# A change to a kernel

A Trainium2 kernel in Tile. Each change is traced through the code before it is run; then its result is given, and at the end why.

## The reference

~~~python
import jax, jax.numpy as jnp
from jax import lax
import numpy as np
D_MODEL = 1024
BATCH = 1
SEQ = 512
DEPTH = 2
N_MIXERS = 2
FOURIER_GROUPS = 4
FOURIER_GROUP_DIM = D_MODEL // FOURIER_GROUPS
RET_HEADS = 4
RET_QK_DIM = D_MODEL // RET_HEADS
RET_V_DIM = 2 * RET_QK_DIM
RET_CHUNK = 128
ROPE_BASE = 10000.0
D_FF = -(-8 * D_MODEL // (3 * 256)) * 256
EPS = 1e-6
kernel_name = "hybrid_fourier_retention_adaln_encoder"
def rmsnorm(x, g):
    xf = x.astype(jnp.float32)
    y = xf * lax.rsqrt(jnp.mean(xf * xf, axis=-1, keepdims=True) + EPS)
    return (y * g.astype(jnp.float32)).astype(x.dtype)
def modulate(h, shift, scale):
    return h * (1.0 + scale[:, None, :]) + shift[:, None, :]
def fourier_mixer(h, w_o):
    B, S, D = h.shape
    hg = h.astype(jnp.float32).reshape(B, S, FOURIER_GROUPS, FOURIER_GROUP_DIM)
    f = jnp.fft.fftn(hg, axes=(1, 3), norm="ortho").real.astype(h.dtype)
    return f.reshape(B, S, D) @ w_o
def rotary(x, pos):
    half = x.shape[-1] // 2
    inv_freq = ROPE_BASE ** (-jnp.arange(half, dtype=jnp.float32) / half)
    ang = pos[:, None] * inv_freq[None, :]
    cos, sin = jnp.cos(ang), jnp.sin(ang)
    x1, x2 = x[..., :half], x[..., half:]
    return jnp.concatenate([x1 * cos - x2 * sin, x1 * sin + x2 * cos], axis=-1)
def chunk_retention(q, k, v, log_gamma, inclusive):
    B, H, S, dk = q.shape
    dv = v.shape[-1]
    C = RET_CHUNK
    N = S // C
    to_chunks = lambda a: jnp.moveaxis(a.reshape(B, H, N, C, a.shape[-1]), 2, 0)
    qc, kc, vc = to_chunks(q), to_chunks(k), to_chunks(v)
    t = jnp.arange(C)
    diff = t[:, None] - t[None, :]
    mask = (diff >= 0) if inclusive else (diff > 0)
    lg = log_gamma.astype(jnp.float32)[:, None, None]
    dmask = jnp.where(mask, jnp.exp(jnp.where(mask, diff, 0).astype(jnp.float32) * lg), 0.0)
    tf = t.astype(jnp.float32)[None, :, None]
    q_decay = jnp.exp((tf + 1.0) * lg)
    k_decay = jnp.exp((C - 1.0 - tf) * lg)
    chunk_decay = jnp.exp(C * lg)
    def step(R, xs):
        qb, kb, vb = xs
        scores = jnp.einsum('bhtd,bhsd->bhts', qb, kb) * dmask
        inner = jnp.einsum('bhts,bhsv->bhtv', scores, vb)
        cross = jnp.einsum('bhtd,bhdv->bhtv', qb, R) * q_decay
        R = R * chunk_decay + jnp.einsum('bhsd,bhsv->bhdv', kb * k_decay, vb)
        return R, inner + cross
    R0 = jnp.zeros((B, H, dk, dv), jnp.float32)
    _, out = lax.scan(step, R0, (qc, kc, vc))
    return jnp.moveaxis(out, 0, 2).reshape(B, H, S, dv)
def retention_mixer(h, w_in, w_out, log_g_fwd, log_g_bwd):
    B, S, _ = h.shape
    H, dk, dv = RET_HEADS, RET_QK_DIM, RET_V_DIM
    proj = h @ w_in
    q, k, v, g = jnp.split(proj, [H * dk, 2 * H * dk, 2 * H * dk + H * dv], axis=-1)
    heads = lambda a, d: a.astype(jnp.float32).reshape(B, S, H, d).transpose(0, 2, 1, 3)
    pos = jnp.arange(S, dtype=jnp.float32)
    q = rotary(heads(q, dk), pos)
    k = rotary(heads(k, dk), pos) * (dk ** -0.5)
    v = heads(v, dv)
    y_fwd = chunk_retention(q, k, v, log_g_fwd, True)
    flip = lambda a: jnp.flip(a, axis=2)
    y_bwd = flip(chunk_retention(flip(q), flip(k), flip(v), log_g_bwd, False))
    y = y_fwd + y_bwd
    mu = jnp.mean(y, axis=-1, keepdims=True)
    var = jnp.mean(jnp.square(y - mu), axis=-1, keepdims=True)
    y = (y - mu) * lax.rsqrt(var + EPS)
    y = y.transpose(0, 2, 1, 3).reshape(B, S, H * dv).astype(h.dtype)
    return (jax.nn.silu(g) * y) @ w_out
def swiglu(h, w_in, w_out):
    gate, up = jnp.split(h @ w_in, 2, axis=-1)
    return (jax.nn.silu(gate) * up) @ w_out
def setup_inputs(seed: int = 0) -> dict:
    key = jax.random.key(seed)
    ks = jax.random.split(key, 14)
    D, F = D_MODEL, D_FF
    n_four = len(range(0, DEPTH, N_MIXERS))
    n_ret = len(range(1, DEPTH, N_MIXERS))
    ret_in_w = 2 * RET_HEADS * RET_QK_DIM + 2 * RET_HEADS * RET_V_DIM
    ret_v_w = RET_HEADS * RET_V_DIM
    nrm = lambda k, shape, s: jax.random.normal(k, shape, jnp.float32) * s
    return {
        "x": nrm(ks[0], (BATCH, SEQ, D), 1.0),
        "c": nrm(ks[1], (BATCH, D), 1.0),
        "w_ada": nrm(ks[2], (DEPTH, D, 6 * D), 0.5 * D ** -0.5),
        "b_ada": nrm(ks[3], (DEPTH, 6 * D), 0.01),
        "norm_mix_g": 1.0 + nrm(ks[4], (DEPTH, D), 0.02),
        "norm_ffn_g": 1.0 + nrm(ks[5], (DEPTH, D), 0.02),
        "w_fourier_out": nrm(ks[6], (n_four, D, D), D ** -0.5),
        "w_ret_in": nrm(ks[7], (n_ret, D, ret_in_w), D ** -0.5),
        "w_ret_out": nrm(ks[8], (n_ret, ret_v_w, D), ret_v_w ** -0.5),
        "w_ffn_in": nrm(ks[9], (DEPTH, D, 2 * F), D ** -0.5),
        "w_ffn_out": nrm(ks[10], (DEPTH, F, D), F ** -0.5),
        "final_norm_g": 1.0 + nrm(ks[11], (D,), 0.02),
        "w_ada_final": nrm(ks[12], (D, 2 * D), 0.5 * D ** -0.5),
        "b_ada_final": nrm(ks[13], (2 * D,), 0.01),
    }
def reference(x, c, w_ada, b_ada, norm_mix_g, norm_ffn_g, w_fourier_out, w_ret_in, w_ret_out,
              w_ffn_in, w_ffn_out, final_norm_g, w_ada_final, b_ada_final):
    hidx = jnp.arange(RET_HEADS, dtype=jnp.float32)
    log_g_fwd = jnp.log1p(-jnp.exp2(-5.0 - hidx))
    log_g_bwd = jnp.flip(log_g_fwd)
    c_act = jax.nn.silu(c)
    for i in range(DEPTH):
        mod = c_act @ w_ada[i] + b_ada[i]
        sh1, sc1, g1, sh2, sc2, g2 = jnp.split(mod, 6, axis=-1)
        h = modulate(rmsnorm(x, norm_mix_g[i]), sh1, sc1)
        j = i // N_MIXERS
        if i % N_MIXERS == 0:
            m = fourier_mixer(h, w_fourier_out[j])
        else:
            m = retention_mixer(h, w_ret_in[j], w_ret_out[j], log_g_fwd, log_g_bwd)
        x = x + g1[:, None, :] * m
        h = modulate(rmsnorm(x, norm_ffn_g[i]), sh2, sc2)
        x = x + g2[:, None, :] * swiglu(h, w_ffn_in[i], w_ffn_out[i])
    shf, scf = jnp.split(c_act @ w_ada_final + b_ada_final, 2, axis=-1)
    return modulate(rmsnorm(x, final_norm_g), shf, scf)
_drawn_inputs = setup_inputs
def setup_inputs(seed=0):
    import zlib
    import numpy as np
    out = dict(_drawn_inputs(seed))
    spreads = {}
    factors = {'b_ada': 3.445,
     'norm_mix_g': 6.683,
     'norm_ffn_g': 6.915,
     'final_norm_g': 2.977,
     'b_ada_final': 4.284}
    for name, (base, spread) in spreads.items():
        noise = np.random.default_rng([zlib.crc32(name.encode()), seed]).standard_normal(out[name].shape)
        drawn = base * np.exp(spread * noise) if base else spread * noise
        out[name] = __import__('jax').numpy.asarray(drawn.astype(out[name].dtype))
    for name, factor in factors.items():
        out[name] = (out[name] * factor).astype(out[name].dtype)
    return out
~~~

## The kernel

This version passes the check below. Parts that the changes do not touch are left out, as marked.

~~~python
import math
import numpy as np
import concourse.bass as bass
import concourse.tile as tile
from concourse import mybir
from concourse._compat import with_exitstack
from concourse.masks import make_identity
F32 = mybir.dt.float32
F32R = mybir.dt.float32r
I32 = mybir.dt.int32
AF = mybir.ActivationFunctionType
ALU = mybir.AluOpType
P = 128
D = 1024
S = 512
DEPTH = 2
H = 4
DK = 256
DV = 512
FF = 2816
EPS = 1e-6
NT = S // P
ND = D // P
UNITS = FF // 256
SCALES = [(0, 1), (0, 4), (1, 1), (1, 4), (2, 1)]
VECTORS = SCALES + [(i, ch) for i in range(DEPTH) for ch in (0, 2, 3, 5)] + [(2, 0)]
FFN_SUPER = [(0, 3), (3, 2), (5, 2), (7, 2), (9, 2)]
FFN_AFTER = {3: [0], 5: [1], 7: [2], 10: [3, 4]}
MASK_W = 896
LOOK = 4
LOADS = 4
SUMS = 2
URGENT = 500
def _plan():
    plan = {}
    def put(name, w, layer, k0, nk, c0, nc):
        plan[name] = (w, layer, k0, nk, c0, nc)
# ... lines 38 to 47 left out
        for ch in range(6):
            for q in range(ND):
                put(("ada", i, ch, q), "w_ada", i, None, None, 1024 * ch + P * q, P)
    for ch in range(2):
# ... lines 52 to 63 left out
def _packed(inputs):
# ... lines 65 to 69 left out
    for name, (w, layer, k0, nk, c0, nc) in _plan().items():
        src = inputs[w] if layer is None else inputs[w][layer]
        if k0 is None:
            b = src[:, c0 : c0 + nc].T
        else:
            b = src[k0 * P : (k0 + nk) * P, c0 : c0 + nc].reshape(nk, P, nc).transpose(1, 0, 2)
        lst = parts.setdefault(w, [])
        where[name] = (w, len(lst))
        lst.append(b.reshape(P, D))
    return {w: np.stack(v) for w, v in parts.items()}, where
def _tables():
    t = np.arange(S // 2)
    ang = 2 * np.pi * ((t[:, None] * np.arange(S // 2 + 1)[None, :]) % S) / S
    cos = np.cos(ang)
    cos[0, 1::2] = 0
    seq = np.concatenate([cos, np.zeros((S // 2, 1)), np.sin(ang)[:, : S // 2]], axis=1)
    g = D // 4
    d = np.arange(g)
    ang = 2 * np.pi * ((d[:, None] * d[None, :]) % g) / g
    scale = 1.0 / math.sqrt(S * g)
    cos = np.cos(ang) * scale
    ch = np.concatenate([cos[:, :P], cos[:, P : P + 1], cos[:, 1:P], np.sin(ang[:, :P]) * scale], axis=1)
    half = DK // 2
    f32 = np.float32
    inv = f32(10000.0) ** (-np.arange(half, dtype=f32) / f32(half))
    a = (np.arange(S, dtype=f32)[None, :] * inv.astype(f32)[:, None]).astype(np.float64)
    rot = np.concatenate([np.cos(a), np.sin(a)], axis=1)
    lgf = np.log1p(-np.exp2(-5.0 - np.arange(H)))
    lgb = lgf[::-1]
    diff = np.arange(MASK_W)[None, :] - (S - P) - np.arange(P)[:, None]
    mask = [
        np.where(diff >= 0, np.exp(np.maximum(diff, 0) * lgf[h]), np.exp(np.maximum(-diff, 0) * lgb[h])) * DK**-0.5
        for h in range(H)
    ]
    def rows(x):
        return x.reshape(-1, P, x.shape[1]).transpose(1, 0, 2).reshape(P, -1)
    return {
        "t_seq": rows(seq).astype(f32),
        "t_ch": rows(ch).astype(f32),
        "t_rot": rot.astype(f32),
        "t_mask": np.concatenate(mask, axis=1).astype(f32),
    }
class InOrder:
    def __init__(self, tc, *engines):
        self.tc, self.before = tc, dict.fromkeys(engines)
    def __enter__(self):
        self.known = len(self.tc.nc.cur_bb.bb.instructions)
    def __exit__(self, *_):
        order = mybir.DependencyInfo(mybir.DependencyClass.NoSync, mybir.DependencyReason.DATA)
        for i in self.tc.nc.cur_bb.bb.instructions[self.known :]:
            if i.engine in self.before:
                last = self.before[i.engine]
                if last is not None:
                    self.tc.add_manual_dep(i, last, order, reason="in order")
                self.before[i.engine] = i.name
@with_exitstack
def trunk(ctx, tc, A, where, out):
    nc = tc.nc
    pool = lambda name, bufs, **kw: ctx.enter_context(tc.tile_pool(name=name, bufs=bufs, **kw))
# ... lines 129 to 139 left out
    RS = -8192.0
    def ps():
        return psum.tile([P, 512], F32, name="ps")
    def t2k():
        return tmp.tile([P, 512], F32, name="t2k")
    def t4k(dtype=F32):
        return big.tile([P, D], dtype, name="t4k")
    def held(tag, dtype=F32R):
        return hpool.tile([P, D], dtype, name=tag)
    def tok(m):
        return slice(m * P, (m + 1) * P)
    def half(n):
        return slice(n * 512, (n + 1) * 512)
    def f32(ap):
        return ap.bitcast(F32)
    def k2(t):
        return t.rearrange("p (k c) -> p k c", k=2)
    def k4(t):
        return t.rearrange("p (k c) -> p k c", k=4)
    def split(dst_h, dst_l, src, low=None):
        nc.scalar.copy(out=dst_h, in_=src)
        (low or nc.vector).tensor_tensor(out=dst_l, in0=src, in1=f32(dst_h), op=ALU.subtract)
    def mm3(o, a, b, first, last, **kw):
        (ah, al), (bh, bl) = a, b
        nc.tensor.matmul(o, ah, bh, start=first, stop=False, **kw)
        nc.tensor.matmul(o, ah, bl, start=False, stop=False, **kw)
        nc.tensor.matmul(o, al, bh, start=False, stop=last, **kw)
    def rsqrt_steps(columns, ys):
        ys += [small.tile([P, 1], F32, name=f"rs_y{n}") for n in range(len(columns))]
        us = [small.tile([P, 1], F32, name=f"rs_u{n}") for n in range(len(columns))]
        every = list(zip(columns, ys, us))
        for m, y, u in every:
# ... lines 172 to 174 left out
            )
        yield
        s = 1.0
        for _ in range(3):
            for m, y, u in every:
                nc.vector.scalar_tensor_tensor(out=u, in0=y, scalar=m, in1=y, op0=ALU.mult, op1=ALU.mult)
            yield
            for m, y, u in every:
                nc.vector.scalar_tensor_tensor(
                    out=y, in0=u, scalar=-3.0 * s * s, in1=y, op0=ALU.add, op1=ALU.mult
                )
            yield
            s = -2.0 * s**3
        assert s == RS
    def rsqrt_of(columns):
        ys = []
        for _ in rsqrt_steps(columns, ys):
            pass
        return ys
    def guarded(v, scale):
        m = small.tile([P, 1], F32, name="rs_m")
        nc.vector.tensor_scalar(out=m, in0=v, scalar1=scale, scalar2=EPS, op0=ALU.mult, op1=ALU.add)
        return m
    c_act = const.tile([P, D], F32, name="c_act")
    vectors = const.tile([P, 20 * ND], F32, name="vectors")
    c_cols, gains, bias = vectors[:, 0:ND], vectors[:, ND : 6 * ND], vectors[:, 6 * ND :]
    scratch = pool("scratch", 1, space=bass.MemoryType.DRAM)
    def spot(n, dtype=F32):
        return xpool.tile([P, D], dtype, name=f"x{n}")
    x = [spot(n) for n in range(4)]
    def xt(j):
        return x[j // 2][:, half(j % 2)]
    ident = const.tile([P, P], F32, name="ident")
    warm = small.tile([P, 1], F32, name="warm")
# ... lines 209 to 211 left out
    one = const.tile([1, S // 2], F32R, name="one")
    program = []
    def add(fn, *needs):
        program.append((needs, fn))
    steps, at, fresh = [], {}, []
    state = {"step": 0, "load": 0, "piece": 0}
    loads, ready, mods, low_on, opening, wide = {}, {}, {}, {}, set(), set()
    closing, shares = [], {(0, 1): 2, (0, 0): 2, (0, 3): 4, (0, 4): 4}
    def pieces_of(step):
        if step[0] == "ada" or len(step) != 5:
            return [step]
        kind, i, u, tag, _ = step
        if (kind, i, u) in opening:
            ks = {"1": [(0, 0)], "2": [(1, 0)], "7": [(0, 1), (1, 1)]}
        else:
            ks = {"1": [(0, 0)], "2": [(1, 0), (0, 1)], "6": [(1, 1)]}
        return [(kind, i, u, k, s) for k, s in ks.get(tag, [])]
    def issue(upto):
        while state["load"] < min(upto, len(fresh)):
            name = fresh[state["load"]]
            w, n = where[name]
            if name[:3] in wide and name[4] == 1:
                t = t4k()
            elif name[:3] == ("ada", 0, 1) and name[3] >= 4:
                t = highs.tile([P, D], F32, name="high")
            elif name[:3] == ("ada", 0, 0) and name[3] < 4:
                t = lows.tile([P, D], F32, name="low")
            else:
                t = raws.tile([P, D], F32, name="raw")
            nc.sync.dma_start(out=t, in_=A[w][n])
            loads[name] = t
            state["load"] += 1
    def high_low(raw, on=None):
        h = highs.tile([P, D], F32R, name="high")
        low = lows.tile([P, D], F32R, name="low")
        split(h, low, raw, on)
        return h, low
    def use_next():
        step = steps[state["step"]]
        state["step"] += 1
        state["piece"] += len(pieces_of(step))
        issue(state["piece"] + LOADS)
        if step[0] == "ada":
            conditioning(step, loads.pop(step))
        elif len(step) == 5:
            ready[step] = combined(step)
        else:
            h, low = (k2(t) for t in high_low(loads.pop(step), low_on.get(step)))
            ready[step] = [(h[:, k, :], low[:, k, :]) for k in range(2)]
    def combined(step):
        kind, i, u, tag, _ = step
        r = lambda k, s: loads[kind, i, u, k, s]
        def minus(dst, p, q, eng=nc.gpsimd):
            eng.tensor_tensor(out=dst, in0=p, in1=q, op=ALU.subtract)
        if tag == "1":
            o = high_low(r(0, 0), low_on.get(step))
        elif tag == "2":
            o = high_low(r(1, 0), low_on.get(step))
            if (kind, i, u) not in opening:
                minus(r(0, 0), r(0, 1), r(0, 0))
        elif tag == "7":
            if (kind, i, u) in opening:
                minus(r(0, 0), r(0, 1), r(0, 0))
                minus(r(0, 1), r(1, 1), r(0, 1))
            o = high_low(loads.pop((kind, i, u, 0, 1)))
        elif tag == "6":
            t2 = comb.tile([P, D], F32, name="t2")
            minus(t2, r(1, 1), r(0, 0))
            minus(r(1, 0), r(1, 0), t2)
            o = high_low(t2, low_on.get(step))
            if (kind, i, u) not in opening:
                minus(r(0, 1), r(1, 1), r(0, 1))
        else:
            o = high_low(loads.pop((kind, i, u, *{"5": (0, 0), "3": (1, 1), "4": (1, 0)}[tag])))
        return k4(o[0]), k4(o[1])
    def settle(key, q=ND - 1):
        last = at["ada", *key, q]
        while state["step"] <= last:
            use_next()
        closed()
    def run():
        for needs, fn in program:
            if needs:
                upto = max(at[n] for n in needs) + 1 + LOOK
                while state["step"] < min(upto, len(steps)):
                    use_next()
            fn(*[ready.pop(n) for n in needs])
    def conditioning(step, t):
        _, i, ch, q = step
        n = i * 6 + ch
        if q == 0:
            mods[i, ch] = const.tile([P, ND], F32, name=f"mod{n}")
        v = mods[i, ch]
        nc.vector.scalar_tensor_tensor(
            out=t, in0=t, scalar=1.0, in1=c_act, op0=ALU.mult, op1=ALU.mult, accum_out=v[:, q : q + 1]
        )
        closed()
        size = shares.get((i, ch), ND)
        if (q + 1) % size == 0:
            closing.append((i, ch, q + 1 - size, q))
    def closed():
        if not closing:
            return
        i, ch, first, q = closing.pop()
        v = mods[i, ch][:, first : q + 1]
        cols = lambda n: slice(n * ND + first, n * ND + q + 1)
        nc.vector.tensor_tensor(out=v, in0=v, in1=bias[:, cols(VECTORS.index((i, ch)))], op=ALU.add)
        if (i, ch) in SCALES:
            nc.vector.tensor_tensor(out=v, in0=v, in1=gains[:, cols(SCALES.index((i, ch)))], op=ALU.mult)
    def part(t):
        return slice(t * 256, (t + 1) * 256)
    class Norm:
        def __init__(self, i, sc, sh):
            self.key = (i, sc), (i, sh)
            self.turned, self.mean, self.r = {}, {}, {}
            self.start()
        def sums(self, t, j):
            for c in range(2):
                if j in (0, 4, 7):
                    self.turned[t, c] = ps()
                o = self.turned[t, c]
                nc.tensor.transpose(o[:, tok(j % 4)], xt(j)[:, part(t)][:, tok(c)], ident)
                if j not in (3, 6, 7):
                    continue
                cols = slice(0 if j < 7 else 384, 512 if j != 6 else 384)
                ss = small.tile([P, 1], F32, name=f"ss{c}{j}")
                with tc.high_priority(offset=URGENT):
                    nc.scalar.activation(out=o[:, cols], in_=o[:, cols], func=AF.Square, accum_out=ss)
                    if j == 3:
                        nc.vector.tensor_scalar(out=ss, in0=ss, scalar1=1.0 / D, scalar2=EPS, op0=ALU.mult, op1=ALU.add)
                    else:
                        nc.vector.scalar_tensor_tensor(
                            out=ss, in0=ss, scalar=1.0 / D, in1=self.mean[t, c], op0=ALU.mult, op1=ALU.add
                        )
                self.mean[t, c] = ss
        def rate(self, t):
            o = ps()
            self.r[t] = o[:, 0:256]
            with tc.high_priority(offset=URGENT):
                for c, r in enumerate(rsqrt_of([self.mean[t, c] for c in range(2)])):
                    nc.tensor.transpose(o[:, tok(c)], r.broadcast_to([P, P]), ident)
        def spread(self, t, k):
            for key in self.key:
                settle(key, 4 * k + 3)
            with tc.high_priority(offset=URGENT):
                self.half(t, k)
        def scale(self, t):
            self.rate(t)
            for k in range(2):
                self.spread(t, k)
        def modulated(self, t, j, dst):
            sc, sh = (mods[k][:, j : j + 1] for k in self.key)
            nc.vector.scalar_tensor_tensor(
                out=dst, in0=xt(j)[:, part(t)], scalar=sc, in1=self.r[t], op0=ALU.mult, op1=ALU.mult
            )
            nc.scalar.activation(out=dst, in_=dst, func=AF.Identity, bias=sh)
    class Quarters(Norm):
        TAGS = {"1": 0, "2": 1, "6": 2, "3": 3, "7": 4, "5": 5, "4": 6}
        def start(self):
            self.h, self.l, self.q = {}, {}, {}
        def half(self, t, k):
# ... lines 373 to 375 left out
            def parts(tag, src):
                n = self.TAGS[tag]
                h, low = held(f"a{n}"), held(f"a{n + 7}")
                split(h, low, src)
                self.h[tag], self.l[tag] = k4(h), k4(low)
            def combine(dst, p, q, op):
                nc.vector.tensor_tensor(out=dst, in0=p, in1=q, op=op)
# ... lines 383 to 385 left out
            elif k == 0:
                a11 = self.q[0, 0]
                combine(a11, a11, q, ALU.subtract)
                parts("7", a11)
            else:
                a11, a12, a21 = (self.q.pop(n) for n in ((0, 0), (0, 1), (1, 0)))
                combine(a11, q, a11, ALU.subtract)
                parts("6", a11)
# ... lines 394 to 398 left out
        def op(self, t):
            return self.h[t], self.l[t]
    class Final(Norm):
        def start(self):
            pass
        def half(self, t, k):
            for j in range(4 * k, 4 * k + 4, 2):
                y = t2k()
                for i in range(2):
                    self.modulated(t, j + i, y[:, part(i)])
                nc.sync.dma_start(out=out[j * P : (j + 2) * P, part(t)].rearrange("(k p) t -> p k t", p=P), in_=k2(y))
    def add_gated(key, j, sl, o):
        nc.vector.scalar_tensor_tensor(
            out=xt(j)[:, sl], in0=o, scalar=mods[key][:, j : j + 1], in1=xt(j)[:, sl], op0=ALU.mult, op1=ALU.add
        )
    def out_product(a, names, key, tail, ns=range(2)):
        last = 2 * len(names[0]) - 1
        for n in ns:
            banks = []
            for i, name in enumerate(names[n]):
                def act(w, n=n, i=i, banks=banks):
                    if i == 0:
                        banks += [ps() for _ in range(4)]
                    if 2 * i + 1 == last:
                        settle(key)
                    for j in range(4):
                        for k, b in enumerate(w):
                            kt = 2 * i + k
                            mm3(banks[j], [t[:, tok(j)] for t in b], a(kt), kt == 0, kt == last)
                        if 2 * i + 1 == last:
                            add_gated(key, 4 * n + j, slice(0, S), banks[j])
                add(act, name)
                if tail:
                    tail.pop(0)()
    def out_product_last(a, names, key, following, ns=range(2)):
        w, squared = {}, []
        def act(t, n, *pieces):
            if t == 0:
                w[n] = [b for piece in pieces for b in piece]
                if n == ns[0]:
                    settle(key)
                    made["norm"] = following()
            nxt = made["norm"]
            if ns[0] == n:
                squared.extend((t, j) for j in range(4 * n))
            for c in range(4):
                j = 4 * n + c
                o = ps()[:, 0:256]
                for k, b in enumerate(w[n]):
                    first, last = k == 0, k == len(w[n]) - 1
                    b, m = [p[:, tok(c)] for p in b], [p[:, part(t)] for p in a(k)]
                    mm3(o, b, m, first, last)
                with tc.high_priority(offset=URGENT):
                    add_gated(key, j, part(t), o)
                squared.append((t, j))
                while len(squared) > SUMS:
                    nxt.sums(*squared.pop(0))
                if (t, j) == (1, 3 if ns[0] == 0 else 6):
                    nxt.rate(0)
                    nxt.spread(0, 0)
                    if ns[0] == 0:
                        nxt.spread(0, 1)
        for t in range(2):
            for n in ns:
                add(lambda *p, t=t, n=n: act(t, n, *p), *(names[n] if t == 0 else ()))
    def last_sums():
        for j in range(ND - SUMS, ND):
            made["norm"].sums(1, j)
    made = {}
    def fourier():
        hs = S // 2
        f = []
        def front():
            tab, xin, cs = [], {}, []
            nc.sync.dma_start(out=vectors, in_=A["vectors"])
            for n in range(2):
                o = ps()
                for j in range(4):
                    nc.tensor.transpose(o[:, tok(j)], c_cols[:, 4 * n + j : 4 * n + j + 1].broadcast_to([P, P]), ident)
                cs.append(o)
            for p in range(2):
                for m in (p, p + 2):
# ... lines 481 to 483 left out
                nc.sync.dma_start(out=t, in_=A["t_seq"][:, p * (S + 2) : (p + 1) * (S + 2)])
                tab.append(t)
            issue(12)
            cht = held("a13", F32)
            nc.sync.dma_start(out=cht[:, 0 : 6 * P], in_=A["t_ch"])
            ch = cht[:, 0 : 6 * P].rearrange("p (k c) -> p k c", k=2)
            banks = {}
            def turn(m):
                for k in range(2):
# ... lines 493 to 495 left out
                    for i in range(2):
# ... lines 497 to 499 left out
                        elif m == 2:
                            nc.scalar.copy(out=dst[:, :, hs : hs + 1], in_=src[:, :, 0:1])
                            nc.scalar.copy(out=dst[:, :, S - P + 1 : S], in_=src[:, :, P - 1 : 0 : -1])
                        else:
                            nc.scalar.copy(out=dst[:, :, hs + 1 : hs + 1 + P], in_=src[:, :, ::-1])
            tabs, means, e, o, eh, el, oh, ol = ([] for _ in range(8))
            halves = [half(n) for n in range(2)]
            for p in range(2):
                th, tl = (held(f"a{2 * p + n}")[:, 0 : S + 2] for n in range(2))
                nc.gpsimd.tensor_scalar(out=th, in0=tab[p], scalar1=1.0, scalar2=0.0, op0=ALU.mult, op1=ALU.add)
                nc.gpsimd.tensor_tensor(out=tl, in0=tab[p], in1=f32(th), op=ALU.subtract)
                tabs.append((th, tl))
                for n, v in enumerate((eh, el, oh, ol)):
                    v.append(held(f"a{4 + 4 * p + n}"))
                e.append(t4k())
                o.append(t4k())
            def squares(p):
                means.append([])
                for m, junk in ((p, el[p]), (p + 2, ol[p])):
                    ss = small.tile([P, 1], F32, name=f"ss{m}")
                    nc.scalar.activation(out=junk, in_=xin[m], func=AF.Square, accum_out=ss)
                    means[p].append(ss)
            def fold(p, c):
                nc.vector.scalar_tensor_tensor(
                    out=e[p][:, c], in0=xin[p][:, c], scalar=rs[0], in1=o[p][:, c], op0=ALU.mult, op1=ALU.add
                )
                nc.scalar.copy(out=eh[p][:, c], in_=e[p][:, c])
                yield
                nc.vector.scalar_tensor_tensor(
                    out=o[p][:, c], in0=xin[p][:, c], scalar=rs[0], in1=o[p][:, c], op0=ALU.mult, op1=ALU.subtract
                )
                nc.scalar.copy(out=oh[p][:, c], in_=o[p][:, c])
                yield
            def scaled(p):
                for c in halves:
                    nc.vector.tensor_scalar(
                        out=o[p][:, c], in0=xin[p + 2][:, c], scalar1=rs[1], scalar2=None, op0=ALU.mult
                    )
            def lows_of(p):
                for c in halves:
                    nc.vector.tensor_tensor(out=el[p][:, c], in0=e[p][:, c], in1=f32(eh[p][:, c]), op=ALU.subtract)
                    nc.gpsimd.tensor_tensor(out=ol[p][:, c], in0=o[p][:, c], in1=f32(oh[p][:, c]), op=ALU.subtract)
                    yield
            with InOrder(tc, mybir.EngineType.Activation):
                for n in range(2):
                    nc.scalar.activation(out=one[:, n::2], in_=ident[0:1, :], func=AF.Copy, scale=0.0, bias=float(n))
                nc.vector.tensor_scalar(out=gains, in0=gains, scalar1=1.0 / RS, scalar2=None, op0=ALU.mult)
                scales = bias[:, 0 : len(SCALES) * ND]
                nc.vector.tensor_scalar(out=scales, in0=scales, scalar1=1.0, scalar2=None, op0=ALU.add)
                squares(0)
                for n, c in enumerate(cs):
                    nc.scalar.activation(out=c_act[:, half(n)], in_=c, func=AF.Silu)
                rs = rsqrt_of([guarded(m, 1.0 / D) for m in means[0]])
                squares(1)
                scaled(0)
                for c in halves:
                    for _ in fold(0, c):
                        pass
                more = []
                parts = rsqrt_steps([guarded(m, 1.0 / D) for m in means[1]], more)
                for todo in (range(2), lows_of(0), range(3)):
                    for _ in todo:
                        next(parts, None)
                rs = more
                scaled(1)
                for c in halves:
                    for _ in fold(1, c):
                        pass
                for _ in lows_of(1):
                    pass
            pairs = [
                (((eh[p], el[p]), 0, hs + 2, 0), ((oh[p], ol[p]), hs, hs, hs + 2), tabs[p]) for p in range(2)
            ]
            for p, (even, odd, tabs) in enumerate(pairs):
                for d in range(ND):
                    if p == 0:
                        banks[d] = ps()
                    for t, c, w, at in (even, odd):
                        mm3(
                            banks[d][:, c : c + w], [v[:, tok(d)] for v in t], [v[:, at : at + w] for v in tabs],
                            p == c == 0, p == 1, skip_group_check=True,
                        )
                    if p == 0:
                        for v in odd[0]:
                            nc.tensor.matmul(
                                banks[d][:, 0:hs], v[0:1, tok(d)], one, start=False, stop=False, skip_group_check=True
                            )
            a, sines = [], []
            for g in range(4):
                settle((0, 1), min(2 * g + 2, ND - 1))
                t = k2(held(f"a{g}", F32))
                for k in range(2):
                    d = 2 * g + k
                    nc.scalar.mul(out=t[:, k, :], in_=banks[d], mul=mods[0, 1][:, d : d + 1])
                a.append(t)
                if g % 2 == 0:
                    o = k2(ps())
                for k in range(2):
                    nc.tensor.matmul(o[:, g % 2, :], ch[:, k, 2 * P :], t[:, k, hs:S], start=k == 0, stop=k == 1)
                if g % 2 == 0:
                    continue
                q = k2(t2k())
                nc.scalar.copy(out=q, in_=o)
                nc.gpsimd.memset(q[:, :, 0:1], 0.0)
                sines += [q[:, i, :] for i in range(2)]
                turn(g // 2)
                turn(2 + g // 2)
            made.update(ch=ch, a=a, sines=sines)
        def halves_of(g):
            ch, a, q = made["ch"], made["a"][g], made["sines"][g]
            tiles = []
            for i in range(2):
                o = ps()
                for k in range(2):
                    nc.tensor.matmul(
                        o[:, 0 : hs + 1], ch[:, k, tok(i)], a[:, k, 0 : hs + 1], start=k == 0, stop=k == 1
                    )
                tiles.append((o, t2k(), k2(held(f"a{4 + 2 * g + i}"))))
            yield
            for (o, t, p), signs in zip(tiles, ((ALU.subtract, ALU.add), (ALU.add, ALU.subtract))):
                nc.scalar.copy(out=t[:, hs : hs + 1], in_=o[:, hs : hs + 1])
                nc.vector.tensor_tensor(out=t[:, 0:hs], in0=o[:, 0:hs], in1=q, op=signs[0])
                nc.vector.tensor_tensor(
                    out=t[:, hs + 1 : S], in0=o[:, hs - 1 : 0 : -1], in1=q[:, hs - 1 : 0 : -1], op=signs[1]
                )
                nc.scalar.copy(out=p[:, 0, :], in_=t)
            yield
            for o, t, p in tiles:
                nc.vector.tensor_tensor(out=p[:, 1, :], in0=t, in1=f32(p[:, 0, :]), op=ALU.subtract)
                f.append((p[:, 0, :], p[:, 1, :]))
        going, order = [], InOrder(tc, mybir.EngineType.DVE)
        def stage(g):
            if g < 4:
                settle((0, 0), 2 * g)
            with tc.high_priority(offset=URGENT):
                for it in going[: max(g - 1, 0)]:
                    next(it, None)
            if g < 4:
                settle((0, 0), min(2 * g + 2, ND - 1))
                a = made["a"][g]
                nc.vector.scalar_tensor_tensor(
                    out=a[:, :, 0], in0=mods[0, 0][:, 2 * g : 2 * g + 2], scalar=float(S), in1=a[:, :, 0],
                    op0=ALU.mult, op1=ALU.add,
                )
                going.append(halves_of(g))
                next(going[g])
            with tc.high_priority(offset=URGENT):
                for it in going[max(g - 1, 0) : g]:
                    next(it, None)
        def ordered(fn, *args):
            with order:
                fn(*args)
        add(lambda: ordered(front))
        names = [[("wo", n, g) for g in range(4)] for n in range(2)]
        for n in names:
            for name in n:
                low_on[name] = nc.gpsimd
        stages = [lambda g=g: add(lambda: ordered(stage, g)) for g in range(6)]
        for st in stages[:3]:
            st()
        out_product(lambda k: f[k], names, (0, 2), stages[3:], ns=[0])
        out_product_last(lambda k: f[k], names, (0, 2), lambda: Quarters(0, 4, 3), ns=[1])
    class Unit:
        def __init__(self, kind, i, u, quarter, turned=False, urgent=0):
            self.key, self.quarter, self.turned, self.urgent = (kind, i, u), quarter, turned, urgent
        def p(self, tag):
            add(lambda w: self.product(tag, w), (*self.key, tag, 0))
        def ps(self, tags):
            for tag in tags:
                self.p(tag)
        def product(self, tag, w):
            norm = made["norm"]
            if tag in "127":
                self.__dict__["xwz"["127".index(tag)]] = ps()
            o = {"1": "x", "2": "w", "6": "x", "7": "z", "5": "x", "3": "x", "4": "z"}[tag]
            o = self.__dict__[o]
            for j in range(2):
                for k in range(4):
                    a = [t[:, k, tok(j) if self.turned else slice(0, 256)] for t in norm.op(tag)]
                    b = [t[:, k, slice(0, 256) if self.turned else tok(j)] for t in w]
                    if not self.turned:
                        a, b = b, a
                    mm3(
                        o[:, j * 256 : (j + 1) * 256], a, b, tag in "127" and j == k == 0, k == 3, skip_group_check=True,
                    )
            copies = {"1": "c11", "6": "c21", "5": "c22"}
            plus = {"2": "c11", "5": "c22", "4": "c21"}
            with tc.high_priority(offset=URGENT):
                if tag in copies:
                    t = t2k()
                    nc.scalar.copy(out=t, in_=o)
                    self.__dict__[copies[tag]] = t
                if tag in plus:
                    t = self.__dict__[plus[tag]]
                    nc.vector.tensor_tensor(out=t, in0=t, in1=self.z if tag == "5" else o, op=ALU.add)
            if tag in "2534":
                t, c, done = {"2": (0, 0, "c11"), "5": (1, 1, "c22"), "3": (0, 1, "x"), "4": (1, 0, "c21")}[tag]
                with tc.high_priority(offset=self.urgent):
                    self.quarter(t, c, self.__dict__[done], tag == "3")
    def first_units(u0, u1, u2, channels=False):
        for u in (u0, u1, u2):
            opening.add(u.key)
            for t in ("126" if u is u0 else "1" if u is u1 else "2"):
                low_on[(*u.key, t, 0)] = nc.gpsimd
        wide.add(u1.key)
        spread = lambda t, k: add(lambda: made["norm"].spread(t, k))
        u0.p("1")
        if channels:
            add(last_sums)
            u1.p("1")
            add(lambda: made["norm"].rate(1))
            spread(1, 0)
            u2.p("1")
# ... lines 713 to 716 left out
            u2.p("2")
        else:
            add(last_sums)
            u0.p("2")
            u1.p("1")
            add(lambda: made["norm"].scale(1))
            u1.p("2")
            u2.ps("12")
# ... lines 725 to 727 left out
    def swiglu(hid):
        c = {}
        def quarter(t, s, a, in_psum):
            if s == 0:
                nc.scalar.activation(out=a, in_=a, func=AF.Silu)
            c[t, s] = a
            if not c.keys() >= {(t, 0), (t, 1)}:
                return
            sg, up = c[t, 0], c[t, 1]
# ... lines 737 to 745 left out
    def ffn(i, following):
        hid, tail = [], []
        units = [Unit("fi", i, u, swiglu(hid)) for u in range(UNITS)]
        def drain():
            if tail:
                tail.pop(0)()
        def out_of(s):
            u0, nu = FFN_SUPER[s]
            names = [[("fo", i, u, n) for u in range(u0, u0 + nu)] for n in range(2)]
            a = lambda k: hid[2 * u0 + k]
            if s + 1 < len(FFN_SUPER):
                out_product(a, names, (i, 5), tail)
            else:
                out_product_last(a, names, (i, 5), following)
        first_units(*units[:3], channels=i == 0)
        for n in range(1, UNITS):
# ... lines 762 to 768 left out
            elif n > 2:
# ... lines 770 to 773 left out
                u.ps("675")
            tail.extend([lambda u=u: u.p("3"), lambda u=u: u.p("4")])
            for s in FFN_AFTER.get(n, []):
                out_of(s)
    def retention(i, following):
        r, tail, banks = {}, [], {}
        turns = lambda h, *ms: add(lambda: [turn(m, h) for m in ms])
        def drain():
            if tail:
                tail.pop(0)()
        def keep_x():
            for n in range(4):
                r["x", n] = scratch.tile([P, D], F32, name=f"keep{n}")
                nc.sync.dma_start(out=r["x", n], in_=x[n])
        def load_rot(n):
            r["rot"] = k2(spot(n))
            nc.sync.dma_start(out=r["rot"], in_=A["t_rot"].rearrange("p (k t) -> p k t", t=S))
        def load_mask(h):
            r["mask"] = spot(0)
            nc.sync.dma_start(out=r["mask"][:, 0:MASK_W], in_=A["t_mask"][:, h * MASK_W : (h + 1) * MASK_W])
        def rotary():
            new = {}
            def quarter(t, s, a, in_psum):
                if s not in new:
                    new[s] = r["qk"[s]] = k2(t4k(F32R)), k2(t4k(F32R))
                hi, lo = new[s]
                sl = slice(t * 256, (t + 1) * 256)
                u, v = t2k(), t2k()
                nc.vector.tensor_tensor(out=k2(u), in0=k2(a), in1=r["rot"][:, :, sl], op=ALU.mult)
                nc.vector.tensor_tensor(out=k2(v), in0=k2(a), in1=r["rot"][:, ::-1, sl], op=ALU.mult)
                nc.vector.tensor_tensor(out=u[:, 0:256], in0=u[:, 0:256], in1=u[:, 256:512], op=ALU.subtract)
                nc.vector.tensor_tensor(out=u[:, 256:512], in0=v[:, 0:256], in1=v[:, 256:512], op=ALU.add)
                split(hi[:, :, sl], lo[:, :, sl], k2(u))
            return quarter
        def values_in():
            new = {}
            def quarter(t, s, a, in_psum):
                if t not in new:
                    new[t] = r["v", t] = k2(t4k(F32R)), k2(t4k(F32R))
                vh, vl = new[t]
                sl = slice(s * 256, (s + 1) * 256)
                split(vh[:, :, sl], vl[:, :, sl], k2(a))
            return quarter
        def gated():
            def quarter(t, s, a, in_psum):
                sg = t2k() if in_psum else a
                nc.scalar.activation(out=sg, in_=a, func=AF.Silu)
                if "yn" in r:
                    times(t, s, sg)
                else:
                    r["early"] = t, s, sg
            return quarter
        def times(t, s, sg):
            yn = r["yn"][t][:, :, s * 256 : (s + 1) * 256]
            nc.vector.tensor_tensor(out=yn, in0=yn, in1=k2(sg), op=ALU.mult)
        def scores(st):
            sc = ps()
            (qh, ql), (kh, kl) = r["q"], r["k"]
            for d in range(2):
                mm3(sc, (kh[:, d, tok(st)], kl[:, d, tok(st)]), (qh[:, d, :], ql[:, d, :]), d == 0, d == 1)
            p = k2(spot(1 + st % 2, F32R))
            pf = t2k()
            a = S - P - st * P
            nc.vector.tensor_tensor(out=pf, in0=sc, in1=r["mask"][:, a : a + S], op=ALU.mult)
            split(p[:, 0, :], p[:, 1, :], pf)
            r["p", st] = p
        def values():
            y = [ps() for _ in range(NT)]
            for st in range(NT):
                p = r.pop(("p", st))
                vh, vl = r["v", st // 2]
                for m in range(NT):
                    mm3(
                        y[m], (p[:, 0, tok(m)], p[:, 1, tok(m)]), (vh[:, st % 2, :], vl[:, st % 2, :]), st == 0, st == NT - 1
                    )
                if st + 2 < NT:
                    scores(st + 2)
            r["yn"] = [k2(spot(3 + n)) for n in range(2)]
            for m in range(NT):
                st6 = small.tile([P, 6], F32, name="st6")
                mv = small.tile([P, 2], F32, name="mv")
                sc = small.tile([P, 1], F32, name="gn_scale")
                sh = small.tile([P, 1], F32, name="gn_shift")
                nc.vector.bn_stats(out=st6, in_=y[m])
                nc.vector.bn_aggr(out=mv, in_=st6)
                (rs,) = rsqrt_of([guarded(mv[:, 1:2], 1.0)])
                nc.vector.tensor_scalar(out=sc, in0=rs, scalar1=1.0 / RS, scalar2=None, op0=ALU.mult)
                nc.vector.scalar_tensor_tensor(out=sh, in0=mv[:, 0:1], scalar=-1.0, in1=sc, op0=ALU.mult, op1=ALU.mult)
                nc.scalar.activation(
                    out=r["yn"][m // 2][:, m % 2, :], in_=y[m], func=AF.Identity, scale=sc, bias=sh
                )
            if "early" in r:
                times(*r.pop("early"))
        def turn(m, h):
            o = ps()
            for k in range(4):
                nc.tensor.transpose(o[:, tok(k)], r["yn"][m // 2][:, m % 2, tok(k)], ident)
            if h < H - 1:
                if m == 0:
                    r["z", h] = scratch.tile([P, 4, S], F32, name=f"z{h}")
# ... lines 874 to 882 left out
        def load_z(h, tags):
            parts = [k2(held(t) if tags else t4k(F32R)) for t in tags or range(4)]
            r["zz", h] = [parts[0:2], parts[2:4]]
            for k in range(4):
                t = t2k()
                nc.sync.dma_start(out=t, in_=r["z", h][:, k, :])
                zh, zl = r["zz", h][k // 2]
                split(zh[:, k % 2, :], zl[:, k % 2, :], t)
# ... lines 891 to 906 left out
        def unit(kind, h):
            quarter, turned = {"qk": (rotary, False), "v": (values_in, True), "g": (gated, True)}[kind]
            return Unit(kind, 0, h, quarter(), turned, URGENT if h else 0)
        def later(u):
            tail.extend([lambda: u.p("3"), lambda: u.p("4")])
# ... lines 912 to 965 left out
        def back():
            for n in range(4):
                x[n] = spot(n)
                nc.sync.dma_start(out=x[n], in_=r["x", n])
# ... lines 970 to 973 left out
        out_product_last(lambda k: [t[:, k % 2, :] for t in r["z"][k // 2]], names, (i, 2), following)
    def chunk(i, ch):
        return [("ada", i, ch, q) for q in range(ND)]
    def phase(fn, *args):
        start = len(program)
        fn(*args)
        return [n for needs, _ in program[start:] for n in needs]
    def mix(blocks, extra, skip, every):
        order = list(blocks[:skip])
        for n, b in enumerate(blocks[skip:]):
            if extra and n % every == 0:
                order.append(extra.pop(0))
            order.append(b)
        assert not extra
        return order
# ... lines 989 to 995 left out
    first, second = (chunk(0, 4)[n : n + 4] + chunk(0, 3)[n : n + 4] for n in (0, 4))
# ... lines 997 to 1005 left out
def kernel(**inputs):
# ... lines 1007 to 1021 left out
    for name, a in arrays.items():
        a = np.ascontiguousarray(a)
        feeds[f"in_{name}"] = a
        A[name] = nc.dram_tensor(f"in_{name}", a.shape, mybir.dt.from_np(a.dtype), kind="ExternalInput").ap()
    out = nc.dram_tensor("out_y", (D, S), F32, kind="ExternalOutput").ap()
# ... lines 1027 to 1031 left out
~~~

## The check

Each version is built for the chip and then run in the instruction-level simulator with its race detector on. The run must end, and the outputs must be finite and agree with the reference within bounds. A version can fail by a data race, a semaphore race, a deadlock, NaN or inf, wrong values, a read of memory that it has not written, or a refusal by the build. The simulator fills memory that was never written with NaN and refuses most reads of bytes that still belong to an earlier tile. Tile gives a tile its slot at its first write; tiles of one tag take their slots in the order in which the code first writes them, while other ready work may be reordered; a deadlock over slots is found when the kernel is built.

## Change 1, to the kernel above

~~~diff
--- before.py
+++ after.py
@@ -288,7 +288,10 @@
         last = at["ada", *key, q]
         while state["step"] <= last:
             use_next()
-        closed()
+        for name, it in closing:
+            if name[:2] == key and name[2] <= q:
+                for _ in it:
+                    pass
     def run():
         for needs, fn in program:
             if needs:
@@ -305,17 +308,16 @@
         nc.vector.scalar_tensor_tensor(
             out=t, in0=t, scalar=1.0, in1=c_act, op0=ALU.mult, op1=ALU.mult, accum_out=v[:, q : q + 1]
         )
-        closed()
+        for _, it in closing:
+            next(it, None)
         size = shares.get((i, ch), ND)
         if (q + 1) % size == 0:
-            closing.append((i, ch, q + 1 - size, q))
-    def closed():
-        if not closing:
-            return
-        i, ch, first, q = closing.pop()
+            closing.append(((i, ch, q), closed(i, ch, q + 1 - size, q)))
+    def closed(i, ch, first, q):
         v = mods[i, ch][:, first : q + 1]
         cols = lambda n: slice(n * ND + first, n * ND + q + 1)
         nc.vector.tensor_tensor(out=v, in0=v, in1=bias[:, cols(VECTORS.index((i, ch)))], op=ALU.add)
+        yield
         if (i, ch) in SCALES:
             nc.vector.tensor_tensor(out=v, in0=v, in1=gains[:, cols(SCALES.index((i, ch)))], op=ALU.mult)
     def part(t):
@@ -586,7 +588,8 @@
                             )
             a, sines = [], []
             for g in range(4):
-                settle((0, 1), min(2 * g + 2, ND - 1))
+                settle(*((0, 1), 2 * g + 3) if g < 3 else ((0, 0), 1))
+                settle((0, 1), 2 * g + 1)
                 t = k2(held(f"a{g}", F32))
                 for k in range(2):
                     d = 2 * g + k
@@ -628,14 +631,20 @@
                 nc.vector.tensor_tensor(out=p[:, 1, :], in0=t, in1=f32(p[:, 0, :]), op=ALU.subtract)
                 f.append((p[:, 0, :], p[:, 1, :]))
         going, order = [], InOrder(tc, mybir.EngineType.DVE)
-        def stage(g):
+        def lows_of_two(g):
             if g < 4:
                 settle((0, 0), 2 * g)
-            with tc.high_priority(offset=URGENT):
-                for it in going[: max(g - 1, 0)]:
-                    next(it, None)
+            if g >= 2:
+                with tc.high_priority(offset=URGENT):
+                    next(going[g - 2], None)
+        def sums_of_two(g):
+            if g < 3:
+                settle((0, 0), 2 * g + 2)
+            if 0 < g < 5:
+                with tc.high_priority(offset=URGENT):
+                    next(going[g - 1])
             if g < 4:
-                settle((0, 0), min(2 * g + 2, ND - 1))
+                settle((0, 0), 2 * g + 1)
                 a = made["a"][g]
                 nc.vector.scalar_tensor_tensor(
                     out=a[:, :, 0], in0=mods[0, 0][:, 2 * g : 2 * g + 2], scalar=float(S), in1=a[:, :, 0],
@@ -643,9 +652,6 @@
                 )
                 going.append(halves_of(g))
                 next(going[g])
-            with tc.high_priority(offset=URGENT):
-                for it in going[max(g - 1, 0) : g]:
-                    next(it, None)
         def ordered(fn, *args):
             with order:
                 fn(*args)
@@ -654,10 +660,14 @@
         for n in names:
             for name in n:
                 low_on[name] = nc.gpsimd
-        stages = [lambda g=g: add(lambda: ordered(stage, g)) for g in range(6)]
-        for st in stages[:3]:
-            st()
-        out_product(lambda k: f[k], names, (0, 2), stages[3:], ns=[0])
+        for g in range(2):
+            add(lambda g=g: ordered(lows_of_two, g))
+            add(lambda g=g: ordered(sums_of_two, g))
+        add(lambda: ordered(lows_of_two, 2))
+        def between(g):
+            add(lambda: ordered(sums_of_two, g))
+            add(lambda: ordered(lows_of_two, g + 1))
+        out_product(lambda k: f[k], names, (0, 2), [lambda g=g: between(g) for g in range(2, 5)], ns=[0])
         out_product_last(lambda k: f[k], names, (0, 2), lambda: Quarters(0, 4, 3), ns=[1])
     class Unit:
         def __init__(self, kind, i, u, quarter, turned=False, urgent=0):
~~~

### Trace

1. The hunks in order.
 - `settle`: the single `closed()` call becomes a loop over `closing` that exhausts entries with `name[:2] == key and name[2] <= q`.
 - `conditioning`/`closed`: every entry of `closing` advances one step per conditioning. `closed` is now a generator, with the bias add first, a `yield`, then the gains multiply. It touches the `mods` columns.
 - `front`: two settles per g instead of one, before `held(f"a{g}", F32)`.
 - `stage` splits into `lows_of_two` and `sums_of_two`. These touch PSUM tag `ps`, tag `t2k` and `a4..a11`.
 - The program order changes: direct adds for g = 0, 1 and the lows of 2, then `between(2..4)` as the tail of `out_product`.

2. Does `settle(*((0, 1), 2 * g + 3) if g < 3 else ((0, 0), 1))` parse and give sound keys? The star applies to the whole conditional. The calls are ((0,1),3), ((0,1),5), ((0,1),7), then ((0,0),1). Each is followed by ((0,1),2g+1), with values 1, 3, 5, 7. `shares` gives (0,1) size 2, so entries end at q = 1, 3, 5, 7. `nc.scalar.mul` reads columns 2g and 2g+1. For g = 0 the entry (0,1,1) is exhausted by the first call, since 1 <= 3. For g = 3 the second call exhausts (0,1,7). The `name[2] <= q` test closes this place.

3. Can the earlier consumption upset the load slots? Consuming through (0,0,1) raises `state["piece"]`, so `issue(state["piece"] + LOADS)` asks for a few more loads. (0,0,q<4) sit in `lows` and (0,1,q>=4) in `highs`. Later `raw` writes follow in code order, after the conditionings that read the older tiles. The step order between these chunks is left out, but the printed consumption stays in program order and shows no wait cycle.

4. Do the generators of `halves_of` reach `f` in time? Each has two yields; its third `next` runs the lows and ends.
 - lows(0) does nothing. sums(0) starts going[0].
 - lows(1) does nothing. sums(1) takes going[0] to its second yield and starts going[1].
 - lows(2) ends going[0] and appends f[0], f[1].
 - act i=0 reads f[0], f[1].
 - between(2): sums(2) advances going[1] and starts going[2]; lows(3) ends going[1].
 - act i=1 reads f[2], f[3].
 - between(3) ends going[2], and between(4) advances and ends going[3] before act i=3 reads f[6], f[7].
 
 The guard `0 < g < 5` gives sums(4) its going[3]; `if g < 4` starts no fifth. The only `next` without a default is a second one, which yields. Indices close.

5. PSUM in that order: sums(g) emits the reads of the older pair of banks before the two new `ps()` tiles are written. Formerly the new pair was started first. At sums(2), four accumulating banks from act i=0 and the pair of going[1] are outstanding, and the pair's readers come ahead of going[2]'s first writes. No added bank demand appears. The `t2k` tiles of g are first written in its second stage and released in its third, in code order.

6. Is the (0,0) modulation ready for `a[:, :, 0]`? sums(g) settles 2g+2 for g < 3, then 2g+1. `shares[(0,0)]` is 2, so entry (0,0,2g+1) is exhausted before `mods[0, 0][:, 2 * g : 2 * g + 2]` is read. (0,0) is not in `SCALES`, so only the bias add matters.

7. `closing` is never emptied. Exhausted generators stay, and `next(it, None)` on them is harmless. Arguments of `closed` are bound per call, so no late binding changes a chunk.

8. Does every reader still get finished columns? `add_gated` users call `settle(key)` with q = 7, which exhausts entries ending at 7. `Norm.spread` is different: it calls `settle(key, 4 * k + 3)`, so q = 3 for k = 0. For (0,4) and (0,3), `shares` gives size 4, so entries are (…,3) and (…,7), and q = 3 finishes the first. For (1,1), (1,0), (1,4), (1,3), (2,1) and (2,0), `size = shares.get((i, ch), ND)` is 8. The only entry is (i, ch, 7), and `7 <= 3` is false. The settle made for k = 0 therefore never finishes these chunks.

9. What else can finish them? Each later conditioning gives one step: one for a shift chunk, two for a scale chunk. A chunk followed by another chunk of eight is finished this way. The old `closed()` had no key or q test, so any settle completed the pending chunk, including `settle(key)` at the head of `out_product_last`. That cover is gone: `settle((1, 5))` now skips entries of other keys.

10. Follow `Final`, with keys (2,1) and (2,0). Its first spread is in `out_product_last` at (t,j) == (1,3): `nxt.rate(0)`, `nxt.spread(0, 0)`, `nxt.spread(0, 1)`. By then all steps may already be consumed, since `run` looks ahead up to `len(steps)`. In spread(0,0), settle((2,1),3) and settle((2,0),3) leave an unfinished entry with q = 7 untouched. `self.half(0, 0)` then emits `modulated` for j = 0..3, reading columns 0..3. Only spread(0,1), with q = 7, emits the missing add, after those reads. Tile orders the add behind the reads as a WAR dependency, so there is no race; the values are simply early.

11. Is one of the two the last conditioning chunk of the kernel? The lines giving the order are left out. By use, (2,1) and (2,0) are needed after every other chunk: (1,5) is settled in the first `out_of` of `ffn(1)`, while the final pair is first read at the very end. A last chunk has no conditioning after it, so its entry would get no step at all. If (2,0) is last, the first four shift columns for the first 256 tokens lack `b_ada_final`, which the inputs enlarge by 4.284. If (2,1) is last, the bias and the gain multiply are both missing. The same gap threatens (1,1)/(1,0) or (1,4)/(1,3) where a phase boundary leaves too few following conditionings.

12. Is the early data finite? The columns hold sums written through `accum_out`, so unwritten memory is not read there. The output stays finite but wrong by an amount an fp32-split kernel's bounds should expose.

13. Weighing: the reordered Fourier stages, banks and indices close on printed lines. The open fault is `name[2] <= q` against eight-column chunks at k = 0. Whether it bites rests on the left-out chunk order, and natural use puts the final modulation last. The forecast is finite wrong values, with a pass possible if a later chunk happens to advance every such entry.

Verdict before the run: it gives wrong values (chance of passing: 40 in 100).

### Result

The version gave wrong values.

~~~text
output 0 (1, 512, 1024): relative error 4.060e+02 (under 2e-2 is asked for); farthest at (0, 121, 450): 49583.87890625 for -36.763980865478516
~~~

## Trying a fix

Steps 8, 10 and 11 found it. Place (0, 121, 450) lies in `Final`'s first 256 tokens, j = 3. The message's 49583.88 for -36.76 fits a missing `gains` factor, which carries 1/`RS`, in chunk (2, 1). Entries must be named by their first column.

~~~diff
--- before.py
+++ after.py
@@ -313,5 +313,5 @@
         size = shares.get((i, ch), ND)
         if (q + 1) % size == 0:
-            closing.append(((i, ch, q), closed(i, ch, q + 1 - size, q)))
+            closing.append(((i, ch, q + 1 - size), closed(i, ch, q + 1 - size, q)))
     def closed(i, ch, first, q):
         v = mods[i, ch][:, first : q + 1]
~~~

`settle(key, 3)` now finds an eight-column entry as first column 0, so both `Final` chunks, and those of layer 1, are finished before `modulated` reads them. Two-column and four-column entries that hold a column up to q are finished too; later ones keep their stepwise closing. No tile or bank is added. The small risks are a changed DVE order under `InOrder` and a second fault hidden behind this large error. Passing is likely. Chance of passing: 90 in 100.

The patched version passed the check.

The run confirms the patch; the patched version was not run on a chip. It cures the fault and keeps the generators and the split stages; it can give up some stepwise closing, since `settle((0, 0), 2 * g)` now finishes the two-column entry that starts at column `2 * g` if that entry is already pending, which rests on left-out step order. "Must be named by their first column" is too strong: dropping the index test would also do. "`settle(key, 3)` now finds" holds only once q = 7 is conditioned, which rests on left-out step order.

## Why change 1 failed

The rule comes from the code: a column of `mods` may be read only after `closed` has added its bias, and a scale column, whose key is in `SCALES`, only after `closed` has also run past its `yield` to the `gains` multiply. A pending entry therefore has to be finished when it holds any column up to the q asked for that the caller then reads, not only when it ends there. Before the change, `closed()` had no key or q test, so any settle finished the pending entry. Program order itself was wrong, so a chip would compute wrong values too (not run).

The trace in hindsight. Step 8 decided the case with `7 <= 3` for chunks of eight, and step 10 followed it to `Final`. Two details of the trace are false, and neither bears on the result. In step 2 the second call for g = 3 does not exhaust (0,1,7): the call ((0,1),7) of g = 2 has already done so. In step 4 the `next` on `going[g - 1]` is not the only one without a default: `next(going[g])` has none either, and it is a first `next`, which also yields.

Steps 11 and 13 rested on the left-out chunk order and kept both (2, 1) and (2, 0) open. The result points to (2, 1), because a missing shift bias alone could not give an error of that size. It does not show whether layer 1 chunks were also read early. The patched version covers those too, since each of their entries now carries first column 0. Step 3's slot argument also rested partly on left-out step order, and both versions ran to their outputs.

To carry over. When a flush that finished any pending item is replaced by one filtered on key and index, check every caller's index against the last index of each item, above all for items larger than the callers' stride.
